# A change to a kernel

A Trainium2 kernel in raw Bass. Each change is traced through the code before it is run; then its result is given, and at the end why.

## The inputs

From the reference program:

~~~python
D_MODEL = 1024
BATCH = 1
SEQ = 256
DEPTH = 1
N_HEADS_A = 8
HEAD_DIM = 64
WIDTH_A = N_HEADS_A * HEAD_DIM
IDX_HEADS = 8
IDX_DIM = 64
TOPK_MAX = 256
N_HEADS_B = 8
WIDTH_B = N_HEADS_B * HEAD_DIM
N_BUCKETS = 32
MAX_DISTANCE = 128
PEER_HEADS = 8
N_KEYS = 128
N_EXPERTS = N_KEYS * N_KEYS
PEER_QDIM = 256
PEER_HALF = PEER_QDIM // 2
PEER_TOPK = 16
Q_BLOCK = 128
TOK_CHUNK = 128
EPS = 1e-6
IN_SPLIT_SIZES = (WIDTH_A, WIDTH_A, WIDTH_A,
                  IDX_HEADS * IDX_DIM, IDX_DIM, IDX_HEADS,
                  WIDTH_B, WIDTH_B, WIDTH_B,
                  D_MODEL, D_MODEL)
IN_WIDTH = 3 * WIDTH_A + IDX_HEADS * IDX_DIM + IDX_DIM + IDX_HEADS + 3 * WIDTH_B + 2 * D_MODEL
MEM_LEN = 256
CONV_CH = D_MODEL // 4
MOBA_WIDTH = D_MODEL // 2
N_MOBA_HEADS = MOBA_WIDTH // HEAD_DIM
GLA_WIDTH = D_MODEL // 4
N_GLA_HEADS = 4
GLA_DV = GLA_WIDTH // N_GLA_HEADS
GLA_DK = GLA_DV // 2
GLA_KEY_WIDTH = N_GLA_HEADS * GLA_DK
GLA_GATE_RANK = 16
GLA_CHUNK = 64
def setup_inputs(seed=0):
    out = dict(first_inputs(seed))
    for name, value in second_inputs(seed + 1).items():
        if name != "x":
            out[name + "_2"] = value
    return out
def setup_inputs(seed=0):
    import zlib
    import numpy as np
    out = dict(_drawn_inputs(seed))
    spreads = {}
    factors = {'b_ada': 3.869,
     'norm1_g': 3.13,
     'norm2_g': 2.907,
     'sc_conv_b_2': 6.102,
     'gla_b_gate_2': 8.0,
     'gla_norm_g_2': 4.015,
     'norm_xattn_g_2': 8.0,
     'norm_mem_g_2': 7.302,
     'ffn_conv_b_2': 23.552,
     'norm_ffn_g_2': 8.0}
    for name, (base, spread) in spreads.items():
        noise = np.random.default_rng([zlib.crc32(name.encode()), seed]).standard_normal(out[name].shape)
        drawn = base * np.exp(spread * noise) if base else spread * noise
        out[name] = __import__('jax').numpy.asarray(drawn.astype(out[name].dtype))
    for name, factor in factors.items():
        out[name] = (out[name] * factor).astype(out[name].dtype)
    return out
~~~

## The kernel

This version passes the check below. Parts that the changes do not touch are left out, as marked.

~~~python
import math
from contextlib import ExitStack
import numpy as np
import concourse.bass as bass
from concourse import mybir
from concourse.alu_op_type import AluOpType as ALU
ACT = mybir.ActivationFunctionType
# ... lines 8 to 13 stand in the diff
UNIT = 1024
NEG = -1.0e30
LOW = -3.0e38
GONE = -3.4e38
EPS = 1e-6
PARTS = (1, 0, 2, 3, 4, 5)
class Port:
# ... lines 21 to 23 left out
    def wait_ge(self, sem, v):
        if self.met.get(id(sem), 0) < v:
            self.e.wait_ge(sem, v)
            self.met[id(sem)] = v
class Tally:
    def __init__(self, sem):
        self.sem = sem
        self.n = 0
    def up(self, ins):
        ins.then_inc(self.sem, 1)
# ... lines 34 to 47 left out
def flat(ap):
    return ap.rearrange("p a b -> p (a b)")
def tri3(ap, n):
    return ap.rearrange("p (a b) -> p a b", a=n)
# ... lines 52 to 56 left out
    def add(self, name, n, where, kind="split"):
# ... lines 58 to 64 left out
        turn, last, uses = {}, {}, {}
        self.slot, self.use, self.slot_prev = [0] * n, [0] * n, [None] * n
        for i, (_, _, where, _) in enumerate(self.units):
# ... lines 68 to 76 left out
        last, at, hi, raw = {}, {}, 0, 0
        order, newest, before = {}, None, ()
# ... lines 79 to 152 left out
def stream_plan():
# ... lines 154 to 171 left out
    PQ0, U0, PA0, UP0, QI0 = P.at["w_pq", 0], P.at["u", 0], P.at["w_pa", 0], P.at["w_up", 0], P.at["w_qi", 0]
# ... lines 173 to 180 left out
    def on_pool(i):
        if i in first or O0 <= i < UP0 or i >= DN6:
            return False
        if QI0 <= i < QI0 + 2:
# ... lines 185 to 191 stand in the diff
         ("lin", "w_qa", 4, 8), ("lin", "w_ka", 4, 8), ("nat", "w_va", 512), ("lin", "w_g", 16, 8), ("lin", "w_pb", 8, 4),
         ("lin", "w_pa", 8, 4), ("lin", "w_o", 8, 8), ("lin", "w_pq", 16, 8), ("lin", "u", 128, 8)]
        + [("one", "v")] * 128 + [("nat", "w2_xv", 256)]
        + [("lin", "w2_mq", 4, 8), ("lin", "w2_mk", 4, 8), ("nat", "w2_mv", 512), ("one", "w2_lr"), ("lin", "w2_gk", 2, 8),
# ... lines 196 to 233 left out
def sums_before(q):
    return sum(SUMS[:q])
TB0 = 56
def gated_before(c):
# ... lines 238 to 243 stand in the diff
        for p in range(blocks):
            n[eng] += ins
            out[name, p] = (eng, n[eng])
            if name == "u" and gated_before(p):
                n["V"] += 1
                out["gated", p] = ("V", n["V"])
    return out
def build(nc, A, out, scratch, x_kept):
    with ExitStack() as ctx:
        V, S, G, TE, SP = nc.vector, nc.scalar, nc.gpsimd, nc.tensor, nc.sync
        P = stream_plan()
        U = P.units
        EV = evac_counts()
        bank_of, att_bank = block_banks(), attention_banks()
        def sb(name, shape, dt=F32, where=ctx):
            return where.enter_context(nc.sbuf_tensor(name, shape, dt))
        def sem(name):
            return ctx.enter_context(nc.semaphore(name))
        ringb = sb("ringb", [128, 4, UNIT])
        split = sb("split", [128, 3, 2, UNIT], F32R)
        xT = sb("xT", [128, 8, T])
        H = sb("H", [128, 2, 8, T], F32R)
        cst = sb("cst", [128, 768])
        vecs = sb("vecs", [128, A["vecs"].shape[1]])
        mod = sb("mod", [128, 48])
        sm = sb("sm", [128, 160])
        cond = sb("cond", [128, 8])
        rT = sb("rT", [128, 5, T])
        banks = [ctx.enter_context(nc.psum_tensor(f"bank{i}", [128, 512], F32)) for i in range(8)]
        with ExitStack() as ph:
            far = sb("far", [128, 3, UNIT], where=ph)
            PA = sb("PA", [128, 20672], where=ph)
            Yb = sb("Yb", [128, 2, 4, T], F32R, where=ph)
            Ya = sb("Ya", [128, 2, 4, T], F32R, where=ph)
            zbuf = sb("zbuf", [128, 2, 3, 384], where=ph)
            split1 = sb("split1", [128, 1, 2, UNIT], F32R, where=ph)
# ... lines 280 to 287 stand in the diff
            Ym = sb("Ym", [128, 2, 8, T], F32R, where=ph)
            MH = sb("MH", [128, 2, 8, T], F32R, where=ph)
            PB = sb("PB", [128, 16384], where=ph)
            sc_g = sb("sc_g", [128, 1792], where=ph)
        with ExitStack() as ph:
            act_t = sb("act_t", [128, 2, 22, T], F32R, where=ph)
            split4 = sb("split4", [128, 4, 2, UNIT], F32R, where=ph)
            ftmp = sb("ftmp", [128, 4, 768], where=ph)
# ... lines 296 to 303 left out
        up_strict, bd64, iota = cst[:, 384:512], cst[:, 512:640], cst[:, 640:768]
        up2 = up_strict.rearrange("p (o i) -> p o i", o=1).broadcast_to((128, 2, 128))
        qiT, kiT, qaT, kaT, va, qbT, kbT, vb, sg, bm, madd, relw, sc_a = pieces(
            PA, 1024, 256, 1024, 1024, 1024, 1024, 1024, 1024, 4096, 3072, 384, 2304, 3072)
        qi3, qa3, ka3, va3, qb3, kb3, vb3 = (tri3(qiT, 4), tri3(qaT, 4), tri3(kaT, 4), tri3(va, 2), tri3(qbT, 4), tri3(kbT, 4), tri3(vb, 2))
        sg3, bm3 = tri3(sg, 16), tri3(bm, 8)
        relb, wk = relw[:, 0:2048], relw[:, 2048:2304]
        xs3 = tri3(relb, 8)
        ohs = sc_a[0:32, :]
        zs = [flat(zbuf[:, i, :, :]) for i in range(2)] + [relw[:, 0:1152], relw[:, 1152:2304]]
        zs = [[z[:, i * 384:(i + 1) * 384] for i in range(3)] for z in zs]
        def diagonals(z):
            return tri3(z, 3)[:, 0:3:2, :]
        P3 = PR[:, :].rearrange("p (i t) -> p i t", t=T)
# ... lines 318 to 321 left out
        tv = PR[:, o96 + 4608:o96 + 5120].rearrange("p (t c k) -> p t c k", t=2, c=16)
        ti = PR[:, o96 + 5120:o96 + 5632].rearrange("p (t c k) -> p t c k", t=2, c=16)
        tf = PR[:, o96 + 5632:o96 + 6144].rearrange("p (t c k) -> p t c k", t=2, c=16)
        eq = PR[:, o96 + 6144:o96 + 8192]
        qh = [PR[:, 22528 + i * 512:22528 + (i + 1) * 512] for i in range(3)]
# ... lines 327 to 333 stand in the diff
        cf = [(Hf[:, i * 512:i * 512 + 256], Hf[:, i * 512 + 256:i * 512 + 512]) for i in range(8)]
        xkT, xv, bmm, mqT, mkT, mv, ccT, uT, ctmp, gqk, goT, gv, lrT, sc_b, gt = pieces(
            PB, 512, 512, 3072, 1024, 1024, 1024, 512, 516, 512, 512, 512, 512, 256, 3072, 2560)
        mem3, bmm3 = tri3(bmm[:, 0:2048], 8), tri3(bmm, 8)
        fn, s2, sqs = sc_b[:, 0:2048], sc_b[:, 2048:2304], sc_b[:, 2304:2560]
        gf2 = tri3(sc_g[:, 0:1024], 8)
        uv = tri3(uT, 2)
# ... lines 341 to 352 left out
        slot_in = [sem(f"slot_in{i}") for i in range(13)]
        vecs_in, cst_in, x_in, oh_in, rb_in, sk_in, mem_in, bmm_in, wg_in, bg_in, gc_in = (
            sem(n) for n in ("vecs_in", "cst_in", "x_in", "oh_in", "rb_in", "sk_in", "mem_in", "bmm_in", "wg_in", "bg_in", "gc_in"))
        skew_out, skew_in, y_out = sem("skew_out"), sem("skew_in"), sem("y_out")
        hi_done, lo_v, lo_g, pe_done, ev_a, ev_v = (sem(n) for n in ("hi_done", "lo_v", "lo_g", "pe_done", "ev_a", "ev_v"))
        cond_done, ada_done, ada_sum, mod_done, mod_prep = (sem(n) for n in ("cond_done", "ada_done", "ada_sum", "mod_done", "mod_prep"))
        sq_done, sq_add, sq_sum, rt_done, nw_done, r_done, n_t, n_hi, n_lo, n_keep = (
            sem(n) for n in ("sq_done", "sq_add", "sq_sum", "rt_done", "nw_done", "r_done", "n_t", "n_hi", "n_lo", "n_keep"))
        c_half, c_eps = sem("c_half"), sem("c_eps")
        gf_done, s2_sum, s2_cp, z_done, kp_done = (sem(n) for n in ("gf_done", "s2_sum", "s2_cp", "z_done", "kp_done"))
        b_rep, b_mm, b_cp = sem("b_rep"), sem("b_mm"), sem("b_cp")
        wi_t, wi_v, x_qk, x_rel, x_c, x_ws, x_af, x_md, x_ma, x_bm = (
            sem(n) for n in ("wi_t", "wi_v", "x_qk", "x_rel", "x_c", "x_ws", "x_af", "x_md", "x_ma", "x_bm"))
        k_qk, k_abs, k_e1, k_ln, k_min, k_lb, k_lm, k_m1, k_cum, k_suf, k_e2, k_m2, k_av, k_yh, k_yl = (
            sem(n) for n in ("k_qk", "k_abs", "k_e1", "k_ln", "k_min", "k_lb", "k_lm", "k_m1", "k_cum", "k_suf", "k_e2", "k_m2", "k_av", "k_yh", "k_yl"))
        a_qk, a_l, a_mx, a_ng, a_e, a_rc, a_sc, a_tr, a_pt, a_av, a_yh, a_yl = (
            sem(n) for n in ("a_qk", "a_l", "a_mx", "a_ng", "a_e", "a_rc", "a_sc", "a_tr", "a_pt", "a_av", "a_yh", "a_yl"))
# ... lines 370 to 376 stand in the diff
        f_id, f_t1, f_t2, f_e, f_x, f_hi, f_lo = (sem(n) for n in ("f_id", "f_t1", "f_t2", "f_e", "f_x", "f_hi", "f_lo"))
        def ada_bank(g):
            return 3 if g == 1 else 6
        bias_bank = (0, 1, 2, 4, 5, 0, 1, 2)
        def evac(name, p):
            eng, n = EV[name, p]
# ... lines 383 to 389 left out
        def squares_sum(q):
            return sqs if q == 3 else rT[:, 2, :]
# ... lines 392 to 400 left out
        ATT_A = dict(heads=8, i0=0, l0=0, q=qa3, k=ka3, v=va3, bias=bias_a, nk=lambda t: t + 1, lanes=lanes(sc_a), Y=Ya, y0=0)
        ATT_M = dict(heads=8, i0=8, l0=8, q=tri3(mqT, 4), k=tri3(mkT, 4), v=tri3(mv, 2), bias=bias_m, nk=lambda t: t + 1, lanes=lanes(sc_b), Y=Ym, y0=2)
        ATT_X = dict(heads=4, i0=16, l0=16, q=tri3(xqT, 2), k=tri3(xkT, 2), v=tri3(xv, 2), bias=None, nk=lambda t: 2, lanes=lanes_x, Y=Ym, y0=0)
        def items(att):
            return [(pair, t, par) for pair in range(att["heads"] // 4) for t in range(2) for par in range(2)]
        def lane(att, it):
            z = it % len(att["lanes"])
            L, PT = att["lanes"][z]
            return tri3(L, 2), tri3(PT, 2), sm[:, 80 + 8 * z:88 + 8 * z]
        def tensor_program(t):
# ... lines 411 to 413 left out
            def mm(o, l, r, start, stop):
                return TE.matmul(o, l, r, start=start, stop=stop, skip_group_check=True)
# ... lines 416 to 523 left out
            def sum_up(q, src, first, last):
                mm(banks[7][:, 0:T], ones, src, first, last).then_inc(sq_sum, 1)
# ... lines 526 to 534 left out
            def attend(att, need):
# ... lines 536 to 538 left out
                def scores(it):
                    pair, tt, par = its[it]
                    W = 128 * att["nk"](tt)
# ... lines 542 to 550 left out
                def turned(it):
                    pair, tt, par = its[it]
                    nk = att["nk"](tt)
                    L, _, _ = lane(att, it)
# ... lines 555 to 591 left out
            def bias_tables(heads):
                for h in heads:
# ... lines 594 to 596 left out
                    mm(o[:, 0:384], ohs[:, 512 + 128 * h:640 + 128 * h], ohs[:, 0:384], True, True).then_inc(b_mm, 1)
# ... lines 598 to 623 left out
            def index_steps():
                q = 0
                for tt in range(2):
                    W = 128 * (tt + 1)
# ... lines 628 to 645 left out
            def stick_steps():
                yield
                yield
                for w in range(2):
                    for i in range(4):
# ... lines 651 to 656 left out
                        mm(o[:, 256:384], kb3[r, h // 2, 128:256], qb3[r, h // 2, 128:256], True, True).then_inc(k_qk, 1)
# ... lines 658 to 660 left out
                    for i in range(4):
# ... lines 662 to 667 left out
                        mm(o[:, 256:384], tri_gt, z2[:, 256:384], False, True).then_inc(k_cum, 1)
# ... lines 669 to 673 left out
                    for p in range(2):
                        yb = 6 + p
                        claim(yb)
                        for i in (2 * p, 2 * p + 1):
# ... lines 678 to 683 left out
                            mm(o[:, 128:256], vb3[:, 1, 64 * h:64 * h + 64], z1[:, 256:384], False, True).then_inc(k_av, 1)
# ... lines 685 to 708 left out
            def key_scores(c):
# ... lines 710 to 714 left out
                for tt in range(2):
                    for j in range(2):
                        last = mm(o[:, (2 * tt + j) * 128:(2 * tt + j + 1) * 128], z[:, j * T + tt * 128:j * T + (tt + 1) * 128],
# ... lines 718 to 722 left out
            def turn_routes(tt):
                o = claim(3)
                t.wait_ge(rt_f, 2 * tt + 2)
                TE.transpose(o[:, 256:384], cv2[:, tt, :], ident)
                TE.transpose(o[:, 0:128], cpf[:, tt, 0, :], ident)
# ... lines 728 to 739 stand in the diff
                if n == TB0 - 11:
                    turn_routes(0)
                if n == TB0 - 4:
                    turn_routes(1)
                if 0 <= n - TB0 < 64:
                    spread_gates(n - TB0)
            lin("u", 128, hk, normed(1), after_unit=beside_u)
# ... lines 747 to 752 stand in the diff
                wh, wl = unit("v")
                t.wait_ge(c_lo, i + 1)
                hi, lo = cf[i % 8]
                for tt in range(2):
# ... lines 757 to 807 left out
            for k in range(8):
                t.wait_ge(sq_done, 8 * 3 + k + 1)
                mm(banks[3][:, 0:T], gf2[:, k, :], rT[:, square_row(3, k), :], k == 0, k == 7).then_inc(s2_sum, 1)
# ... lines 811 to 828 left out
            def gla_steps():
# ... lines 830 to 888 left out
                mm(banks[6][:, :], bd64, gt[:, 0:512], True, True).then_inc(g_p, 1)
# ... lines 890 to 930 left out
        def scalar_program(s):
            jobs = Jobs()
            st = {"pos": 0}
            def splits():
                for m in P.hi_at[st["pos"]]:
# ... lines 936 to 938 left out
                    if m >= UP0 and P.buf[m] >= 3:
                        s.wait_ge(ev_v, EV["w2_xo", 3][1])
                    S.copy(buf(m)[0], slots[P.slot[m]]).then_inc(hi_done, 1)
# ... lines 942 to 954 left out
            def copy_out(name, p, dst, width=512, rows=128):
                S.copy(dst, take_out(name, p)[0:rows, 0:width]).then_inc(ev_a, 1)
# ... lines 957 to 966 left out
            def square(q, k, src):
# ... lines 968 to 980 left out
                S.activation(rT[:, square_row(q, k), :], src, ACT.Square, scale=1.0 / 32).then_inc(sq_done, 1)
            def squares(q, name):
                def later(c):
                    for i in (2 * c, 2 * c + 1):
                        s.wait_ge(ev_v, EV[name, c][1] - 1 + i % 2)
# ... lines 986 to 988 left out
            def root(q):
                if q == 3:
                    s.wait_ge(s2_sum, 8)
                    s.wait_ge(c_eps, 2)
                    S.activation(s2, banks[3][:, 0:T], ACT.Identity, bias=eps2).then_inc(s2_cp, 1)
                    s.wait_ge(r_done, q)
                    s.wait_ge(z_done, 1)
                    S.activation(rT[:, 1, :], mean(q), ACT.Abs_reciprocal_sqrt).then_inc(rt_done, 1)
# ... lines 997 to 1001 left out
                S.activation(rT[:, 1, :], mean(q), ACT.Abs_reciprocal_sqrt, bias=eps).then_inc(rt_done, 1)
            def hi_of(i):
                return MH[:, 0, :, :] if i == 2 else H[:, 0, :, :]
            def norm_steps(i, shift=None):
                for j in range(8):
                    tmp, hi = rT[:, ROW[j % 4], :] if i else xs3[:, j, :], hi_of(i)[:, j, :]
                    s.wait_ge(n_t, 8 * i + j + 1)
                    if shift:
                        S.activation(hi, tmp, ACT.Identity, bias=shift(j)).then_inc(n_hi, 1)
                    else:
                        S.copy(hi, tmp).then_inc(n_hi, 1)
# ... lines 1013 to 1016 left out
            def attend(att, first_need):
                its = items(att)
                i0 = att["i0"]
                def exps(it):
                    pair, tt, par = its[it]
                    W = 128 * att["nk"](tt)
                    L, _, stt = lane(att, it)
                    if att["bias"]:
                        s.wait_ge(a_mx, i0 + it + 1)
                        src, scale = L[:, :, 0:W], 1.0
                    else:
                        s.wait_ge(a_ng, it + 1)
                        src, scale = tri3(banks[att_bank[i0 + it, "s"]][:, :], 2)[:, :, 0:W], 0.125
# ... lines 1030 to 1032 left out
                def turned(it):
                    pair, tt, par = its[it]
                    W = 128 * att["nk"](tt)
# ... lines 1036 to 1041 left out
                    S.copy(PT[:, :, 0:W], tri3(banks[att_bank[i0 + it, "t"]][:, :], 2)[:, :, 0:W]).then_inc(a_pt, 1)
                def heads_out(it):
                    if it % 4 == 3:
                        s.wait_ge(a_av, i0 + it + 1)
                        for i in range(2):
                            j = att["y0"] + 2 * (it // 4) + i
                            S.copy(att["Y"][:, 0, j, :], banks[2 + i][:, 0:T]).then_inc(a_yh, 1)
# ... lines 1049 to 1067 left out
            def bias_tables(heads):
                for h in heads:
                    s.wait_ge(b_mm, h + 1)
                    S.copy(sg[:, 384 * h:384 * h + 384], banks[bias_bank[h]][:, 0:384]).then_inc(b_cp, 1)
# ... lines 1072 to 1086 left out
            def index_steps():
                q = 0
                for tt in range(2):
                    W = 128 * (tt + 1)
# ... lines 1091 to 1093 left out
                    for par in range(2):
                        for g in range(2):
                            h = par + 4 * g
                            s.wait_ge(x_qk, q + 1)
                            S.activation(rel[:, h:h + 3:2, :], tri3(banks[6 + q % 2][:, :], 2)[:, :, 0:W], ACT.Relu).then_inc(x_rel, 1)
# ... lines 1099 to 1105 left out
            def stick_steps():
# ... lines 1107 to 1109 left out
                for w in range(2):
                    for i in range(4):
# ... lines 1112 to 1114 left out
                        S.activation(zs[i][0], banks[2 + i][:, 0:384], ACT.Abs, scale=0.125).then_inc(k_abs, 1)
                    yield
                    for i in range(4):
                        s.wait_ge(k_abs, 4 * w + i + 1)
                        S.activation(zs[i][0], zs[i][0], ACT.Exp, scale=-1.0).then_inc(k_e1, 1)
                    yield
                    for i in range(4):
                        s.wait_ge(k_e1, 4 * w + i + 1)
                        S.activation(zs[i][0], zs[i][0], ACT.Ln, bias=1.0).then_inc(k_ln, 1)
# ... lines 1124 to 1130 left out
                    for p in range(2):
                        s.wait_ge(k_av, 4 * w + 2 * p + 2)
                        S.copy(Yb[:, 0, 2 * w + p, :], banks[6 + p][:, 0:256]).then_inc(k_yh, 1)
# ... lines 1134 to 1151 left out
            for c in range(4):
                unit("w_pa")
                s.wait_ge(mg_sum, c + 1)
                S.copy(flat(H[:, 0, 2 * c:2 * c + 2, :]), sg[:, c * 512:(c + 1) * 512]).then_inc(mg_hi, 1)
# ... lines 1156 to 1160 left out
            s.wait_ge(ev_v, EV["w_o", 3][1])
# ... lines 1162 to 1165 left out
            def key_scores(c):
                yield
                s.wait_ge(pk_mm, c + 1)
                S.copy(SC[:, :, 2 * c:2 * c + 2, :], banks[c % 2][:, :].rearrange("p (t j n) -> p t j n", t=2, j=2)).then_inc(pk_s, 1)
# ... lines 1170 to 1172 left out
                    s.wait_ge(pk_mm, c - 2)
                copy_out("w_pq", c, qh[c % 3])
                jobs.start(key_scores(c))
            jobs.finish()
            def gate_weights(tt):
# ... lines 1178 to 1193 stand in the diff
                o = tri3(take_out("u", c), 2)
                d, n = P3[:, 2 * c:2 * c + 2, :], gated_before(c)
                if n < T:
                    ins = S.activation(d[:, :, n:T], o[:, :, n:T], ACT.Gelu)
                if n:
                    ins = S.activation(o[:, :, 0:n], o[:, :, 0:n], ACT.Gelu)
                ins.then_inc(ev_a, 1)
            for n in range(128):
# ... lines 1202 to 1214 stand in the diff
                    s.wait_ge(pe_done, P.unit_no[P.at["v", i - 8]])
                S.copy(cf[i % 8][0], P3[:, i, :]).then_inc(c_hi, 1)
            for i in range(4):
                coef(i)
# ... lines 1219 to 1236 left out
            for i in (1, 3):
                S.copy(fn[:, i * 512:(i + 1) * 512], banks[i][:, :]).then_inc(fn_a, 1)
# ... lines 1239 to 1252 left out
            S.activation(rT[:, 1, :], banks[7][:, 0:T], ACT.Abs_reciprocal_sqrt, bias=eps).then_inc(rt_done, 1)
# ... lines 1254 to 1261 left out
            def gla_steps():
# ... lines 1263 to 1269 left out
                S.activation(la, banks[6][:, 0:256], ACT.Abs).then_inc(g_a, 1)
                s.wait_ge(g_a, 1)
                S.activation(la, la, ACT.Exp, scale=-1.0).then_inc(g_a, 1)
                s.wait_ge(g_a, 2)
                S.activation(la, la, ACT.Ln, bias=1.0).then_inc(g_a, 1)
                yield
                s.wait_ge(g_p, 2)
                S.copy(bT, banks[7][:, 0:256]).then_inc(g_a, 1)
                s.wait_ge(g_a, GA["bT"])
                S.activation(eb, bT, ACT.Exp).then_inc(g_a, 1)
                S.activation(en, bT, ACT.Exp, scale=-1.0).then_inc(g_a, 1)
                for c in range(4):
                    S.activation(kend[:, c * 64:(c + 1) * 64], bT[:, c * 64:(c + 1) * 64], ACT.Exp, scale=-1.0,
                                 bias=bT[:, c * 64 + 63:c * 64 + 64]).then_inc(g_a, 1)
# ... lines 1284 to 1286 left out
                for h in range(4):
                    s.wait_ge(g_p, 3 + h)
                    S.copy(AT[:, h, :, :], banks[6 + h % 2][:, 0:256].rearrange("p (t c) -> p t c", t=2)).then_inc(g_a, 1)
                s.wait_ge(g_p, 7)
                S.copy(keN, banks[6][:, 0:256]).then_inc(g_a, 1)
                yield
                yield
                for pr in range(2):
                    s.wait_ge(g_p, 11 + pr)
                    S.copy(oT[:, pr, :], banks[6 + pr][:, 0:256]).then_inc(g_a, 1)
                yield
                s.wait_ge(g_a, GA["o"] + 2)
                S.activation(gt[:, 0:512], oF, ACT.Square, scale=0.125).then_inc(g_a, 1)
                yield
                s.wait_ge(g_p, 13)
                S.activation(gt[:, 0:512], banks[6][:, :], ACT.Abs_reciprocal_sqrt, bias=eps).then_inc(g_a, 1)
# ... lines 1303 to 1305 left out
                S.copy(flat(Ym[:, 0, 6:8, :]), oF).then_inc(g_a, 1)
# ... lines 1307 to 1314 left out
            S.copy(flat(Ym[:, 0, 0:2, :]), ctmp).then_inc(cv_hi, 1)
# ... lines 1316 to 1334 left out
            for c in range(4):
                if c % 2 == 0:
                    unit("w2_xo")
                for i in (2 * c, 2 * c + 1):
                    s.wait_ge(ev_v, EV["w2_xo", c][1] - 1 + i % 2)
# ... lines 1340 to 1342 left out
            def ffn_steps(c):
# ... lines 1344 to 1350 left out
                S.copy(act_t[:, 0, c, :], e).then_inc(f_hi, 1)
            for c in range(22):
# ... lines 1353 to 1356 left out
                for j in range(2):
                    i = 2 * c + j
                    S.activation(ftmp[:, c % 4, j * 256:(j + 1) * 256], o[:, j * T:(j + 1) * T], ACT.Identity, bias=vec("f_b", i),
                                 scale=vec("f_w", 88 + i)).then_inc(f_id, 1)
# ... lines 1361 to 1369 left out
        def vector_program(v):
            jobs = Jobs()
            st = {"pos": 0, "low": 0, "ada": 0, "sum": 0}
            def lows_until(n):
                while st["low"] < n:
                    for m in P.lo_at[st["low"]]:
                        if not P.lo_pool[m]:
                            hi, lo = buf(m)
                            v.wait_ge(hi_done, P.hi_no[m])
                            V.tensor_tensor(lo, slots[P.slot[m]], hi.bitcast(F32), ALU.subtract).then_inc(lo_v, 1)
# ... lines 1380 to 1426 left out
            def newton(y, ms, out, last, e=EPS):
                nw.up(V.scalar_tensor_tensor(out=out, in0=ms, scalar=e, in1=y, op0=ALU.add, op1=ALU.mult))
                v.wait_ge(nw.sem, nw.n)
                nw.up(V.tensor_tensor(out, out, y, ALU.mult))
                v.wait_ge(nw.sem, nw.n)
                V.scalar_tensor_tensor(out=out, in0=out, scalar=3.0, in1=y, op0=ALU.subtract, op1=ALU.mult).then_inc(last, 1)
# ... lines 1433 to 1436 left out
            def norm_steps(i, src, gain, shift=None):
                for j in range(8 if shift is None else 10):
# ... lines 1439 to 1443 left out
                    if shift is not None and j >= 2:
                        v.wait_ge(n_hi, 8 * i + j - 1)
                        V.scalar_tensor_tensor(out=H[:, 1, j - 2, :], in0=rT[:, ROW[(j - 2) % 4], :], scalar=shift(j - 2),
                                               in1=H[:, 0, j - 2, :].bitcast(F32), op0=ALU.add, op1=ALU.subtract).then_inc(n_lo, 1)
# ... lines 1448 to 1463 left out
            def attend(att, first_need):
                its = items(att)
                i0, l0 = att["i0"], att["l0"]
                def soft(it):
                    pair, tt, par = its[it]
                    W = 128 * att["nk"](tt)
                    L, _, stt = lane(att, it)
                    L = L[:, :, 0:W]
# ... lines 1472 to 1479 left out
                        V.scalar_tensor_tensor(out=L, in0=o, scalar=0.125, in1=att["bias"](4 * pair + par, tt, W),
                                               op0=ALU.mult, op1=ALU.add).then_inc(a_l, 1)
# ... lines 1482 to 1487 left out
                def weigh(it):
                    pair, tt, par = its[it]
                    W = 128 * att["nk"](tt)
# ... lines 1491 to 1544 left out
            for j in range(8):
                v.wait_ge(n_hi, j + 1)
                V.scalar_tensor_tensor(out=H[:, 1, j, :], in0=xs3[:, j, :], scalar=mod[:, j:j + 1],
                                       in1=H[:, 0, j, :].bitcast(F32), op0=ALU.add, op1=ALU.subtract).then_inc(n_lo, 1)
# ... lines 1549 to 1552 left out
            V.tensor_scalar(tri3(sm[:, 48:64], 2), tri3(banks[3][:, 0:256], 2)[:, :, 0:8], (64 ** -0.5) * (8 ** -0.5), None, ALU.mult).then_inc(wi_v, 1)
            xc = Tally(x_c)
            def index_steps():
                for tt in range(2):
                    W = 128 * (tt + 1)
# ... lines 1558 to 1565 left out
                    for h in range(1, 8):
                        v.wait_ge(xc.sem, xc.n)
                        ins = V.scalar_tensor_tensor(out=acc, in0=rel[:, h, :], scalar=sm[:, 48 + 8 * tt + h:49 + 8 * tt + h], in1=acc,
# ... lines 1569 to 1571 left out
                    ins.then_inc(x_ws, 1)
                    yield
                    v.wait_ge(x_af, tt + 1)
                    for r in range(8):
                        if r:
                            v.wait_ge(xc.sem, xc.n)
                        xc.up(V.max(sm[:, 64:72], acc))
                        v.wait_ge(xc.sem, xc.n)
# ... lines 1580 to 1582 left out
                    v.wait_ge(xc.sem, xc.n)
# ... lines 1584 to 1590 left out
            def stick_steps():
# ... lines 1592 to 1594 left out
                for w in range(2):
# ... lines 1596 to 1604 left out
                    for i in range(4):
                        v.wait_ge(k_min, 4 * w + i + 1)
                        v.wait_ge(k_ln, 4 * w + i + 1)
                        V.tensor_tensor(zs[i][1], zs[i][1], zs[i][0], ALU.subtract).then_inc(k_lb, 1)
# ... lines 1609 to 1622 left out
                    for p in range(2):
                        j = 2 * w + p
                        v.wait_ge(k_yh, j + 1)
                        V.tensor_tensor(Yb[:, 1, j, :], banks[6 + p][:, 0:256], Yb[:, 0, j, :].bitcast(F32), ALU.subtract).then_inc(k_yl, 1)
# ... lines 1627 to 1649 left out
            for c in range(4):
# ... lines 1651 to 1657 left out
                V.tensor_tensor(flat(H[:, 1, 2 * c:2 * c + 2, :]), g, flat(H[:, 0, 2 * c:2 * c + 2, :]).bitcast(F32), ALU.subtract).then_inc(mg_lo, 1)
# ... lines 1659 to 1672 left out
            def route_steps():
                ti_u = ti[:, :, :, :].bitcast(U32)
                a, e = slice(0, 8), slice(8, 16)
                def behind(k):
                    v.wait_ge(rc.sem, rc.n - k)
                def columns(tt):
                    v.wait_ge(rt_p, tt + 1)
                    V.tensor_copy(rt[:, :, tt * 128:(tt + 1) * 128], banks[3][:, 0:384].rearrange("p (a b) -> p a b", a=3)).then_inc(rt_m, 1)
# ... lines 1681 to 1702 left out
                for tt in range(2):
                    cv, cp = cv2[:, tt, :], cp2[:, tt, :]
# ... lines 1705 to 1731 left out
                    V.tensor_tensor(g2[:, tt, :].rearrange("p (h k) -> p h k", h=8), cv3, cv3[:, :, 0:1].broadcast_to((128, 8, 16)),
                                    ALU.subtract).then_inc(rt_d, 1)
                e3, e4 = eq.rearrange("p (a i) -> p a i", i=16), eq.rearrange("p (h k i) -> p h k i", h=8, k=16)
                io = iota[:, 0:16].rearrange("p (o i) -> p o i", o=1).broadcast_to((128, 128, 16))
                for tt in range(2):
                    cp = cp2[:, tt, :]
                    cv3, g3 = (z[:, tt, :].rearrange("p (h k) -> p h k", h=8) for z in (cv2, g2))
                    v.wait_ge(rt_e, tt + 1)
                    rc.up(V.tensor_scalar(cpa[:, :], cp, 4, None, ALU.logical_shift_right))
                    rc.up(V.tensor_reduce(sm[:, 104:112], g3, AX, ALU.add))
                    behind(1)
                    rc.up(V.tensor_copy(cpf[:, tt, 0, :], cpa[:, :]))
# ... lines 1744 to 1746 left out
                    rc.up(V.tensor_scalar(cpa[:, :], cp, 15, None, ALU.bitwise_and))
                    behind(1)
                    rc.up(V.tensor_tensor(cv3, g3, sm[:, 112:120].rearrange("p (h o) -> p h o", o=1).broadcast_to((128, 8, 16)), ALU.mult))
                    behind(1)
                    rc.up(V.tensor_copy(cpf[:, tt, 1, :], cpa[:, :]))
                    yield
                    for s2 in range(2):
                        ps_ = cpf[:, tt, s2, :].rearrange("p (a o) -> p a o", o=1).broadcast_to((128, 128, 16))
                        tk = tf[:, tt, s2:16:2, :].rearrange("p h (o i) -> p h o i", o=1).broadcast_to((128, 8, 16, 16))
# ... lines 1756 to 1758 left out
                        rc.up(V.tensor_tensor(e3, io, ps_, ALU.is_equal))
# ... lines 1760 to 1767 left out
                        yield
                yield
                yield
                columns(1)
# ... lines 1772 to 1786 stand in the diff
                o = banks[g % 3][:, :].rearrange("p (t i) -> p i t", t=4)
# ... lines 1788 to 1812 stand in the diff
                hi, lo = cf[i % 8]
                v.wait_ge(c_hi, i + 1)
                V.tensor_tensor(lo, P3[:, i, :], hi.bitcast(F32), ALU.subtract).then_inc(c_lo, 1)
            for i in range(4):
                coef(i)
# ... lines 1818 to 1838 left out
            def keep_steps():
                yield
                v.wait_ge(rt_done, 5)
                newton(rT[:, 1, :], banks[7][:, 0:T], banks[7][:, T:2 * T], kp_done)
# ... lines 1843 to 1854 left out
            def gla_steps():
# ... lines 1856 to 1867 left out
                V.tensor_tensor(la, bT, la, ALU.subtract).then_inc(g_v, 1)
# ... lines 1869 to 1900 left out
                V.scalar_tensor_tensor(out=rr, in0=t_, scalar=3.0, in1=sqg, op0=ALU.subtract, op1=ALU.mult).then_inc(g_v, 1)
# ... lines 1902 to 1909 left out
                V.tensor_tensor(flat(Ym[:, 1, 6:8, :]), oF, flat(Ym[:, 0, 6:8, :]).bitcast(F32), ALU.subtract).then_inc(g_v, 1)
# ... lines 1911 to 1917 left out
            V.tensor_tensor(uv[:, :, 2:258], tri3(o[:, :], 2), tri3(ccT, 2), ALU.mult).then_inc(ev_v, 1)
# ... lines 1919 to 1922 left out
            for j in range(2):
                c_ = ctmp[:, j * 256:(j + 1) * 256]
                cc.up(V.tensor_scalar(c_, uv[:, j, 2:258], vec("sc_w", 4 + j), vec("sc_b", j), ALU.mult, ALU.add))
                for tap in (1, 0):
                    v.wait_ge(cc.sem, cc.n)
# ... lines 1928 to 1930 left out
            v.wait_ge(cc.sem, cc.n)
# ... lines 1932 to 1934 left out
            V.tensor_tensor(flat(Ym[:, 1, 0:2, :]), ctmp, flat(Ym[:, 0, 0:2, :]).bitcast(F32), ALU.subtract).then_inc(cv_lo, 1)
# ... lines 1936 to 1962 left out
            def ffn_steps(c):
# ... lines 1964 to 1982 left out
                V.tensor_tensor(act_t[:, 1, c, :], e, act_t[:, 0, c, :].bitcast(F32), ALU.subtract).then_inc(f_lo, 1)
# ... lines 1984 to 1995 left out
        def gpsimd_program(g):
            jobs = Jobs()
            st = {"pos": 0}
            def units(n):
                for _ in range(n):
                    for m in P.lo_at[st["pos"]]:
                        if P.lo_pool[m]:
                            hi, lo = buf(m)
                            g.wait_ge(hi_done, P.hi_no[m])
                            G.tensor_tensor(lo, slots[P.slot[m]], hi.bitcast(F32), ALU.subtract).then_inc(lo_g, 1)
# ... lines 2006 to 2009 left out
            def add_steps(q):
                acc = squares_sum(q)
                for k in range(1, ADDS[q] + 1):
# ... lines 2013 to 2015 left out
                    G.tensor_tensor(acc, acc if k > 1 else rT[:, square_row(q, 0), :], rT[:, square_row(q, k), :], ALU.add).then_inc(sq_add, 1)
# ... lines 2017 to 2020 left out
            def norm_steps(i):
                for j in range(8):
# ... lines 2023 to 2026 left out
                    G.tensor_tensor(lo, tmp, hi, ALU.subtract).then_inc(n_lo, 1)
# ... lines 2028 to 2032 left out
            for h in range(8):
                G.tensor_copy(ohs[:, 512 + 128 * h:640 + 128 * h], ohs[:, 384 + h:385 + h].broadcast_to((32, 128))).then_inc(b_rep, 1)
# ... lines 2035 to 2046 left out
            for tt in range(2):
                W = 128 * (tt + 1)
# ... lines 2049 to 2058 left out
            G.tensor_tensor(bm3[:, :, 0:128], bm3[:, :, 256:384],
                            madd[:, 0:128].rearrange("p (a b) -> p a b", a=1).broadcast_to((128, 8, 128)), ALU.add).then_inc(x_bm, 1)
            g.wait_ge(x_bm, 1)
            G.tensor_tensor(bm3[:, :, 128:384], bm3[:, :, 128:384],
                            madd[:, 128:384].rearrange("p (a b) -> p a b", a=1).broadcast_to((128, 8, 256)), ALU.add).then_inc(x_bm, 1)
# ... lines 2064 to 2266 left out
~~~

## The check

Each version is built for the chip and then run in the instruction-level simulator with its race detector on. The run must end, and the outputs must be finite and agree with the reference within bounds. A version can fail by a data race, a semaphore race, a deadlock, NaN or inf, wrong values, a read of memory that it has not written, or a refusal by the build. The simulator fills memory that was never written with NaN and refuses most reads of bytes that still belong to an earlier tile. The race detector takes semaphore waits and drains, with what follows from them, as order. Queue order serves between TensorE's matmuls and transposes, except in the row-tile case below; on another engine it does not order a compute instruction's write after an earlier compute instruction's read, whatever the distance. It also counts as data races, when nothing orders them, two engines on one PSUM bank and 32-partition quadrant, reads included; two matmuls from different row tiles of one tiling mode into one bank and quadrant; and two Pool instructions in which different Q7 cores both read or both write the same 16 partitions, the cores being counted from each operand's start partition. A wait on an engine's compute instruction covers its earlier compute instructions. Most reads of SBUF or PSUM bytes last written under another tensor's name are refused, padding included.

## Change 1, to the kernel above

~~~diff
--- before.py
+++ after.py
@@ -8,6 +8,7 @@
 F32 = mybir.dt.float32
 U32 = mybir.dt.uint32
 F32R = mybir.dt.float32r
+BF16 = mybir.dt.bfloat16
 AX = mybir.AxisListType.X
 T = 256
 NC = 2048
@@ -185,7 +186,7 @@
             return True
         if XV0 <= i < XV0 + 4:
             return i != XV0 + 2
-        return (PQ0 <= i < U0 + TB0 and i % 2 == 0) or (i >= U0 + TB0 and i % 3 == 0)
+        return (PQ0 <= i < U0 + TB0 and i % 2 == 0) or (i >= U0 + TB0 + 64 and i % 3 == 0)
     P.lows(on_pool)
     P.products(
         [("lin", "w_qi", 4, 8), ("one", "w_ki"), ("one", "w_wi"), ("lin", "w_qb", 4, 8), ("lin", "w_kb", 4, 8), ("nat", "w_vb", 512),
@@ -238,6 +239,10 @@
     return 4 * min(max(2 * c + 2 - TB0, 0), 64)
 def taken_before(g):
     return 2 * ((TB0 + g) // 2)
+def rows_on_act(g):
+    return g % 3 != 0
+def rows_before(g):
+    return g - (g + 2) // 3
 def evac_counts():
     out, n = {}, {"A": 0, "V": 0}
     for name, blocks, eng, ins in EVAC:
@@ -280,8 +285,7 @@
             ada_acc = sb("ada_acc", [128, 2, UNIT], where=ph)
         with ExitStack() as ph:
             PR = sb("PR", [128, 128 * 256], where=ph)
-            cp2 = sb("cp", [128, 2, 128], U32, where=ph)
-            cpa = sb("cpa", [128, 128], U32, where=ph)
+            cpw = sb("cpw", [128, 640], where=ph)
             rt = sb("rt", [128, 3, 256], where=ph)
         far2 = sb("far2", [128, 6, UNIT])
         with ExitStack() as ph:
@@ -327,7 +331,13 @@
         skt = PR[:, 80 * 256:80 * 256 + 2048]
         cpn = rT[:, 4, :]
         xTf = flat(xT[:, :, :])
-        tb = [flat(rT[:, 0:4, :]), xTf[:, 0:1024], xTf[:, 1024:2048]]
+        cp2, cpa = tri3(cpw[:, 0:256].bitcast(U32), 2), cpw[:, 256:384].bitcast(U32)
+        gp = tri3(cpw[:, :].bitcast(BF16), 5)
+        tb = [z.bitcast(BF16) for z in (flat(rT[:, 0:4, :]), xTf[:, 0:1024], xTf[:, 1024:2048])]
+        t_row = [z[:, 0:512].rearrange("p (a i b) -> p a i b", a=2, b=2) for z in tb]
+        t_gate = [z[:, 512:2048].rearrange("p (z a i b) -> p z a i b", z=3, a=2, b=2) for z in tb]
+        t_col = [rt[:, i, :].bitcast(BF16).rearrange("p (a i b) -> p a i b", a=2, b=2) for i in range(2)]
+        iota2 = rt[:, 2, 0:128].bitcast(BF16).rearrange("p (i b) -> p i b", b=2)
         g2 = PR[:, 80 * 256:80 * 256 + 256].rearrange("p (t n) -> p t n", t=2)
         cpf = PR[:, 81 * 256:81 * 256 + 512].rearrange("p (t z n) -> p t z n", t=2, z=2)
         Hf = H[:, :, :, :].rearrange("p a b c -> p (a b c)")
@@ -370,7 +380,8 @@
         mg_sum, mg_hi, mg_lo, pk_mm, pk_s = (sem(n) for n in ("mg_sum", "mg_hi", "mg_lo", "pk_mm", "pk_s"))
         rt_c, rt_d, rt_e, rt_f, rt_p, rt_m = (sem(n) for n in ("rt_c", "rt_d", "rt_e", "rt_f", "rt_p", "rt_m"))
         x_sp, x_re = sem("x_sp"), sem("x_re")
-        t_neg, t_g, t_abs, t_y, t_mm, t_out = (sem(n) for n in ("t_neg", "t_g", "t_abs", "t_y", "t_mm", "t_out"))
+        t_neg, t_p, t_e, t_r, t_g, t_abs, t_y, t_mm, t_out, t_cp = (
+            sem(n) for n in ("t_neg", "t_p", "t_e", "t_r", "t_g", "t_abs", "t_y", "t_mm", "t_out", "t_cp"))
         c_hi, c_lo, fn_a, fn_v, fn_t = (sem(n) for n in ("c_hi", "c_lo", "fn_a", "fn_v", "fn_t"))
         g_p, g_a, g_v, g_g = sem("g_p"), sem("g_a"), sem("g_v"), sem("g_g")
         cv_z, cv_c, cv_hi, cv_lo = sem("cv_z"), sem("cv_c"), sem("cv_hi"), sem("cv_lo")
@@ -728,12 +739,16 @@
                 TE.transpose(o[:, 128:256], cpf[:, tt, 1, :], ident).then_inc(rt_p, 1)
                 freed[3] = (rt_m, tt + 1)
             def spread_gates(g):
-                z = tb[g % 3]
                 o = claim(g % 3)
                 t.wait_ge(t_g, g + 1)
-                t.wait_ge(t_y, g + 1)
+                if rows_on_act(g):
+                    t.wait_ge(t_y, rows_before(g + 1))
+                if g >= 3:
+                    t.wait_ge(t_cp, g - 2)
                 for i in range(4):
-                    last = mm(o[:, i * 128:(i + 1) * 128], z[:, 512 + i * 128:512 + (i + 1) * 128], z[:, i * 128:(i + 1) * 128], True, True)
+                    a, b = divmod(i, 2)
+                    for z in range(3):
+                        last = mm(o[:, i * 128:(i + 1) * 128], t_row[g % 3][:, a, :, b], t_gate[g % 3][:, z, a, :, b], z == 0, z == 2)
                 last.then_inc(t_mm, 1)
                 freed[g % 3] = (t_out, g + 1)
             def beside_u(n):
@@ -747,6 +762,7 @@
             jobs.finish()
             for b in range(4):
                 claim(b)
+            t.wait_ge(t_cp, 64)
             for i in range(128):
                 if i == 85:
                     total(2)
@@ -1178,16 +1194,21 @@
                 s.wait_ge(rt_d, tt + 1)
                 S.activation(g2[:, tt, :], g2[:, tt, :], ACT.Exp).then_inc(rt_e, 1)
             def place_rows(g):
-                z = tb[g % 3]
+                z = t_row[g % 3]
                 if g >= 3:
                     s.wait_ge(t_mm, g - 2)
                 else:
                     s.wait_ge(t_neg, 1)
                     s.wait_ge(x_sp, 16)
                 for i in range(4):
-                    S.activation(z[:, 512 + i * 128:640 + i * 128], iota, ACT.Abs, bias=cpn[:, 4 * g + i:4 * g + i + 1]).then_inc(t_abs, 1)
-                s.wait_ge(t_abs, 4 * g + 4)
-                S.activation(z[:, 512:1024], z[:, 512:1024], ACT.Relu, scale=-1.0, bias=1.0).then_inc(t_y, 1)
+                    S.activation(z[:, i // 2, :, i % 2], iota, ACT.Abs, bias=cpn[:, 4 * g + i:4 * g + i + 1]).then_inc(t_abs, 1)
+                s.wait_ge(t_abs, 4 * rows_before(g + 1))
+                z = tb[g % 3][:, 0:512]
+                S.activation(z, z, ACT.Relu, scale=-1.0, bias=1.0).then_inc(t_y, 1)
+            def gates_ahead(g):
+                n = taken_before(g)
+                s.wait_ge(t_out, g + 1)
+                S.copy(P3[:, n:128, 4 * g:4 * g + 4], banks[g % 3][:, :].rearrange("p (t i) -> p i t", t=4)[:, n:128, :]).then_inc(t_cp, 1)
             def take_u(c):
                 if c >= 40:
                     s.wait_ge(rt_m, 2)
@@ -1202,13 +1223,16 @@
                 unit("u")
                 if n in (28, 40):
                     gate_weights(int(n == 40))
-                if 0 <= n - TB0 + 2 < 64:
+                if 0 <= n - TB0 - 2 < 64:
+                    gates_ahead(n - TB0 - 2)
+                if 0 <= n - TB0 + 2 < 64 and rows_on_act(n - TB0 + 2):
                     place_rows(n - TB0 + 2)
                 if n % 2:
                     take_u(n // 2)
             jobs.finish()
             def coef(i):
                 s.wait_ge(t_out, 64)
+                s.wait_ge(t_cp, 64)
                 if ("gated", i // 2) in EV:
                     s.wait_ge(*evac("gated", i // 2))
                 if i >= 8:
@@ -1772,15 +1796,36 @@
             units("w_pq", 5)
             jobs.start(route_steps())
             units("w_pq", 11)
+            def of_four(x, g):
+                return x[:, 4 * g:4 * g + 4].rearrange("p (a o b) -> p a o b", a=2, o=1).broadcast_to((128, 2, 128, 2))
+            cols2 = iota2.rearrange("p (a i) b -> p a i b", a=1).broadcast_to((128, 2, 128, 2))
+            def parts_of_gates():
+                V.tensor_scalar(cpn, rt[:, 1, :], -1.0, None, ALU.mult).then_inc(t_neg, 1)
+                V.tensor_copy(gp[:, 0:2, :], rt[:, 0:2, :]).then_inc(t_p, 1)
+                V.tensor_copy(gp[:, 2, :], rt[:, 2, :]).then_inc(t_p, 1)
+                v.wait_ge(t_p, 2)
+                V.tensor_tensor(rt[:, 2, :], rt[:, 2, :], gp[:, 2, :], ALU.subtract).then_inc(t_p, 1)
+                v.wait_ge(t_p, 3)
+                V.tensor_copy(gp[:, 3, :], rt[:, 2, :]).then_inc(t_p, 1)
+                v.wait_ge(t_p, 4)
+                V.tensor_tensor(gp[:, 4, :], rt[:, 2, :], gp[:, 3, :], ALU.subtract).then_inc(t_p, 1)
+                v.wait_ge(t_p, 5)
+                V.tensor_copy(iota2, iota.rearrange("p (i b) -> p i b", b=1).broadcast_to((128, 128, 2))).then_inc(t_p, 1)
+                v.wait_ge(t_p, 6)
+            def place_columns(g):
+                if g >= 2:
+                    v.wait_ge(t_g, g - 1)
+                V.tensor_tensor(t_col[g % 2], cols2, of_four(gp[:, 0, :], g), ALU.is_equal).then_inc(t_e, 1)
             def place_gates(g):
-                z = tb[g % 3]
                 if g >= 3:
                     v.wait_ge(t_mm, g - 2)
                 else:
                     v.wait_ge(x_sp, 16)
-                for i in range(4):
-                    k = 4 * g + i
-                    ins = V.tensor_scalar(z[:, i * 128:(i + 1) * 128], iota, rt[:, 0, k:k + 1], rt[:, 2, k:k + 1], ALU.is_equal, ALU.mult)
+                if not rows_on_act(g):
+                    V.tensor_tensor(t_row[g % 3], cols2, of_four(gp[:, 1, :], g), ALU.is_equal).then_inc(t_r, 1)
+                v.wait_ge(t_e, g + 1)
+                for z in range(3):
+                    ins = V.tensor_tensor(t_gate[g % 3][:, z, :, :, :], t_col[g % 2], of_four(gp[:, 2 + z, :], g), ALU.mult)
                 ins.then_inc(t_g, 1)
             def gate(g):
                 n = taken_before(g)
@@ -1788,25 +1833,27 @@
                 d = P3[:, :, 4 * g:4 * g + 4]
                 v.wait_ge(t_mm, g + 1)
                 v.wait_ge(*evac("u", n // 2 - 1))
-                V.tensor_tensor(d[:, 0:n, :], o[:, 0:n, :], d[:, 0:n, :], ALU.mult)
-                V.tensor_copy(d[:, n:128, :], o[:, n:128, :]).then_inc(t_out, 1)
+                V.tensor_tensor(d[:, 0:n, :], o[:, 0:n, :], d[:, 0:n, :], ALU.mult).then_inc(t_out, 1)
             def take_gated(c):
                 n = gated_before(c)
                 o, d = tri3(banks[bank_of["u", c]][:, :], 2)[:, :, 0:n], P3[:, 2 * c:2 * c + 2, 0:n]
                 v.wait_ge(*evac("u", c))
-                v.wait_ge(t_out, n // 4)
+                v.wait_ge(t_cp, n // 4)
                 V.tensor_tensor(d, o, d, ALU.mult).then_inc(ev_v, 1)
             for n in range(128):
                 unit("u")
                 if n == TB0 - 2:
                     jobs.finish()
                     v.wait_ge(rt_m, 2)
-                    V.tensor_scalar(cpn, rt[:, 1, :], -1.0, None, ALU.mult).then_inc(t_neg, 1)
+                    parts_of_gates()
+                    place_columns(0)
                 if 0 <= n - TB0 - 1 < 64:
                     gate(n - TB0 - 1)
+                if 0 <= n - TB0 + 3 < 64 and n >= TB0 - 2:
+                    place_columns(n - TB0 + 3)
                 if 0 <= n - TB0 + 2 < 64:
                     place_gates(n - TB0 + 2)
-                if n % 2 == 0 and ("gated", n // 2 - 1) in EV:
+                if n % 2 and ("gated", n // 2 - 1) in EV:
                     take_gated(n // 2 - 1)
             take_gated(63)
             def coef(i):
~~~

### Trace

1. Hunks, in diff order.
- `BF16` is defined.
- `on_pool` stops giving Pool the lows of units U0+56 to U0+119.
- `rows_on_act`, `rows_before` are new.
- `cp2`/`cpa` tensors become one `cpw` [128,640] fp32.
- Views: `cp2`, `cpa`, `gp` (5×256 bf16 on `cpw`); `tb` as bf16; `t_row`, `t_gate`; `t_col` and `iota2` on `rt`.
- Semaphores `t_p`, `t_e`, `t_r`, `t_cp` are added.
- `spread_gates` does 12 bf16 matmuls per group in bank g%3; a `t_cp` 64 wait precedes the v phase.
- ScalarE: `place_rows` only for g%3≠0, new `gates_ahead`, `coef` waits on `t_cp`.
- VectorE: `parts_of_gates`, `place_columns`, new `place_gates`; `gate` loses its copy; `take_gated` waits on `t_cp` and moves to odd n.

2. Space. The margin is small, so bytes are added up. Shared tensors without `vecs`: 16384+24576+8192+16384+3072+3072... is corrected in place: `cst` counts once, so ringb 16384, split 24576, xT 8192, H 16384, cst 3072, mod 192, sm 640, cond 32, rT 5120 give 74592. The PR phase adds 131072 + 2560 + 3072 = 136704, total 211296. The first phase adds far 12288, PA 82688, Yb 8192, Ya 8192, zbuf 9216, split1 8192, ada_acc 8192 = 136960, total 211552. That phase already fits with the same `vecs`, and the enlarged phase is 256 bytes smaller. `far2` is allocated after the PR phase closes.

3. Aliases in `cpw`. `gp[:,0:2]` is 512 bf16 = fp32 columns 0–255, exactly `cp2`; `gp[:,2]` is columns 256–383, exactly `cpa`. Does the first copy overwrite bytes still being read by VectorE? `columns(1)` waits `rt_p` 2; TensorE reached that after `t.wait_ge(rt_f, 2 * tt + 2)` with tt=1, so `rt_f` 4. The `rt_f` increments stand in left-out lines; the transposed `cpf` planes, though, derive from the last `cpa` contents, and a wait covers earlier VectorE instructions. `rt_m` 2 is then waited before `parts_of_gates`. The printed lines show order. All bytes stay under one tensor name.

4. `parts_of_gates` by hand. `t_p` goes 1 (gp 0,1), 2 (gp 2), wait 2, subtract in place on `rt[:,2]` →3, wait 3, gp 3 →4, wait 4, gp 4 →5, wait 5, `iota2` into `rt[:,2,0:128]` →6, wait 6. Each read-after-write and the overwrite of `rt[:,2]` by `iota2` has its wait. `t_col` overwrites `rt[:,0]` and `rt[:,1]`; their readers, the `cpn` scale and the first copy, precede the wait for 6. `place_columns(0)` comes after it. Order is complete.

5. `place_columns` and `place_gates`. At n=54: columns(0), columns(1), gates(0). At n=55: columns(2) waits `t_g` 1, which ends gates(0), the only reader of `t_col[0]`; then gates(1). For middle g=30, columns(30) waits `t_g` 29, that is gates(28). Last: n=116 runs columns(63), n=117 gates(62), n=... correction follows.

6. Correction: columns(63) falls at n = 63+56−3 = 116 and gates(63) at n = 63+56−2 = 117; gates(62) is also at 116. `v.wait_ge(t_e, g + 1)` orders the read of `t_col`, so both orders hold. Rewriting `t_row`/`t_gate` of g%3 waits `t_mm` g−2, meaning group g−3 is finished on TensorE.

7. First writes into `tb`. `tb[0]` covers rT rows 0–3, and VectorE now writes rows 2 and 3 that ScalarE wrote before. Could older readers still be active? VectorE has waited `rt_e` for both tt (ScalarE), and `rt_p` 2 (TensorE); normalisation reads precede those on their queues. For `xTf`, `x_sp` 16 is waited by both engines. `cpn` sits in row 4, outside `tb[0]`.

8. `place_rows`. `rows_before(2)`=1, `(3)`=2, `(5)`=3, `(64)`=64−22=42. Group 1 waits `t_abs` 4, group 2 waits 8, group 4 waits 12. TensorE waits `t_y` 1, 2, 3 for the same groups. For g=0,3,… VectorE writes `t_row`, and `t_g`, raised by a later VectorE instruction, covers it. The unused `t_r` harms nothing. `t_neg` is raised at n=54; ScalarE's first `place_rows(1)` is at n=55.

9. Legality and values. Operands have three free dims (2,128,2), as the `eq` operands (8,16,16) do. Index values are at most 127, exact in bf16, as are Abs and Relu(1−x). Columns pair as k = 4g+2a+b in `of_four`, in `z[:, i // 2, :, i % 2]` and in `divmod(i, 2)`. Rows stay the stationary operand, columns times gate the moving one. Does bf16 cost precision? Three successive bf16 residues carry about 24 bits, and a one-hot multiplies them exactly; fp32 accumulation restores the gate.

10. PSUM flags. Each of four column ranges opens at z==0 and closes at z==2 before the next opens. The Trainium skill's PSUM page says `first_mm` clears bits over the bank, not data; a finished range receives no further accumulation. No harm.

11. Bank sharing. `gate(g)` reads bank g%3 on VectorE and raises `t_out`; `gates_ahead(g)` waits `t_out` g+1 before ScalarE reads it. Group g+3 claims on `t_out` g+1 and waits `t_cp` (g+3)−2 = g+1. For g=63 the `t_cp` 64 wait precedes the v phase. No two engines meet on a bank.

12. P3 coverage. `taken_before(0)`=56, `(1)`=56, `(63)`=118; `gates_ahead(63)` still copies rows 118–127. Rows below n are multiplied in `gate`, after u block n/2−1 is evacuated. For c=28, `gated_before`=8: groups 0 and 1 both copied rows 56,57, and `take_gated(28)` waits `t_cp` 2. ScalarE's Gelu writes columns 8 up, disjoint. Old routing data under rows 80+ has no live reader: `t_out` follows all of VectorE's routing and `t_mm`.

13. Cycles. `take_gated(c)` runs at VectorE n=2c+3 and needs group 2c+1−56, copied by ScalarE at its n=2c+3, which needs `gate` of VectorE n=2c+2, earlier in its queue. That gate needs TensorE beside unit 2c+1 or so (n−1), and u evacuation by ScalarE at an earlier n. Block c+2 would claim its bank at unit 2c+4 even with two u banks; `block_banks` is left out, yet no cycle shows. n=127 takes c=62 and the closing call takes 63, so `ev_v` order is kept.

14. `on_pool` and tail. The Pool and VectorE loops both read `P.lo_pool[m]`, so each low has one author. `coef` on ScalarE waits `t_out` 64 and `t_cp` 64, and VectorE's follows through `c_hi`. Reload of `xT` is in left-out lines.

15. Weighing. No fault was met. The riskiest new access is ScalarE's read of bank g%3 in `gates_ahead` against TensorE's next write there; `t.wait_ge(t_cp, g - 2)` closes it. The residue is in left-out lines (`block_banks`, the `xT` reload). The forecast is a pass.

Verdict before the run: it passes the check (chance of passing: 86 in 100).

### Result

The version passed the check. It also gave the right result on a Trainium2 chip.

## Why change 1 passed

A near version failed with a data race:

~~~text
PsumBankConflict: PSUM bank conflict (core 0): DVE READ(bank0) and the earlier Activation READ(bank0) both use PSUM bank 0, partitions 0-31, and nothing orders them: the earlier instruction is Activation instruction #347 and engine DVE is only synchronized with Activation instructions through #340.
Prior Instruction I-16390 : ACT TensorCopy wait:S[t_mm]>=1 out=[dt.float32@PR_set+14336:[[32768, 128], [256, 72], [1, 4]]] in=[dt.float32@bank0_set+56:[[512, 128], [1, 72], [128, 4]]]  update:S[t_cp]++1
[cut]
~~~

From that version to this one:

~~~diff
--- before.py
+++ after.py
@@ -1208,5 +1208,5 @@
             def gates_ahead(g):
                 n = taken_before(g)
-                s.wait_ge(t_mm, g + 1)
+                s.wait_ge(t_out, g + 1)
                 S.copy(P3[:, n:128, 4 * g:4 * g + 4], banks[g % 3][:, :].rearrange("p (t i) -> p i t", t=4)[:, n:128, :]).then_inc(t_cp, 1)
             def take_u(c):
@@ -1224,6 +1224,6 @@
                 if n in (28, 40):
                     gate_weights(int(n == 40))
-                if 0 <= n - TB0 - 1 < 64:
-                    gates_ahead(n - TB0 - 1)
+                if 0 <= n - TB0 - 2 < 64:
+                    gates_ahead(n - TB0 - 2)
                 if 0 <= n - TB0 + 2 < 64 and rows_on_act(n - TB0 + 2):
                     place_rows(n - TB0 + 2)
@@ -1854,5 +1854,5 @@
                 if 0 <= n - TB0 + 2 < 64:
                     place_gates(n - TB0 + 2)
-                if n % 2 == 0 and ("gated", n // 2 - 1) in EV:
+                if n % 2 and ("gated", n // 2 - 1) in EV:
                     take_gated(n // 2 - 1)
             take_gated(63)
~~~

The delicate place is bank `g % 3` after a group's matmuls. `gate(g)` on VectorE reads rows 0 to n of each column block, while `gates_ahead(g)` on ScalarE reads rows n to 128 of the same bank and the same partitions. Disjoint columns do not help: the check counts two engines on one bank and quadrant as a race, reads included. The Trainium skill's PSUM page reports the same collision on trn2, ScalarE read with VectorE read included.

This version has `s.wait_ge(t_out, g + 1)`, and `t_out` is raised by the multiply in `gate` that reads the bank. The copy therefore starts after that read. The near version had `s.wait_ge(t_mm, g + 1)`, which also releases VectorE's read, so nothing ordered the two. Its message fits group 0: the ScalarE copy waits `t_mm` at 1, starts at column 56 of `bank0` and takes 72 rows, 128 − 56. VectorE was synchronized with ScalarE only through #340, not #347. The VectorE read is likely `gate(0)`; the message does not name that instruction.

The bank's next writer is held by `t.wait_ge(t_cp, g - 2)`, and after the last group by `t.wait_ge(t_cp, 64)`.

The trace in hindsight. Step 11 decided it: it pairs the VectorE read with ScalarE's copy and closes the pair with the `t_out` wait. Step 15 ranks TensorE's next write as riskiest; the failure actually seen was between the two readers. Step 5's "n=117 gates(62)" is false: gates(62) falls at n=116, as step 6 corrects. Step 13's "needs group 2c+1−56" holds only to c=59; from c=60 `gated_before` is capped at 256, so the last group needed is 63. The order argument survives that. Steps 3, 13 and 14 leaned on left-out lines (the `rt_f` increments, `block_banks`, the `xT` reload); the passing run settles those doubts for the check, and the separate chip run gave the right result.

To carry over. When one engine's read of a PSUM bank is split between VectorE and ScalarE within one quadrant, check that one reader waits on the other's completion and not only on the matmul, because two reads of one bank and quadrant collide even at disjoint columns.
